# A change to a kernel

A Trainium2 kernel in raw Bass. Each change is traced through the code before it is run; then its result is given, and at the end why.

## The inputs

From the reference program:

~~~python
D_MODEL = 1024
BATCH = 1
SEQ = 1024
DEPTH = 1
DEC_BATCH = 8
DEC_SEQ = 16
PAST_LEN = 512
CHUNK = 64
Q_BLOCK = 128
N_HEADS = 8
QK_NOPE = 64
QK_ROPE = 32
V_HEAD = 64
Q_LORA = 256
KV_LORA = 128
ROPE_THETA = 10000.0
MLA_SCALE = (QK_NOPE + QK_ROPE) ** -0.5
CONV_WIDTH = 512
CONV_K = 3
MIX_WIDTH = N_HEADS * V_HEAD + CONV_WIDTH
IN_WIDTH = Q_LORA + KV_LORA + QK_ROPE + 3 * CONV_WIDTH
SPLITS = [Q_LORA, Q_LORA + KV_LORA, Q_LORA + KV_LORA + QK_ROPE,
          Q_LORA + KV_LORA + QK_ROPE + CONV_WIDTH, Q_LORA + KV_LORA + QK_ROPE + 2 * CONV_WIDTH]
N_MEM = 256
X_HEADS = 4
X_HEAD_DIM = D_MODEL // X_HEADS
X_SCALE = X_HEAD_DIM ** -0.5
N_GROUPS = 4
EXPERTS_PER_GROUP = 8
N_EXPERTS = N_GROUPS * EXPERTS_PER_GROUP
TOP_K = 2
D_EXPERT = 512
MOE_BLOCK = 128
ALPHA = (2 * DEPTH) ** 0.25
BETA = (8 * DEPTH) ** -0.25
LN_EPS = 1e-5
RMS_EPS = 1e-6
kernel_name = "hybrid_mla_shortconv_hiermoe_stream_step"
~~~

The reference program's inputs, by name, type and shape:

~~~text
x_prompt: float32 [1, 1024, 1024]
x_sample: float32 [8, 16, 1024]
cache_kv_latent: float32 [1, 8, 512, 128]
cache_k_rope: float32 [1, 8, 512, 32]
cache_conv: float32 [1, 8, 2, 512]
cache_mem_k: float32 [1, 8, 256, 4, 256]
cache_mem_v: float32 [1, 8, 256, 4, 256]
mem_prompt: float32 [1, 256, 1024]
w_in: float32 [1, 1024, 1952]
q_norm_g: float32 [1, 256]
kv_norm_g: float32 [1, 128]
w_uq: float32 [1, 256, 768]
w_ukv: float32 [1, 128, 1024]
conv_w: float32 [1, 3, 512]
w_out: float32 [1, 1024, 1024]
ln1_g: float32 [1, 1024]
ln1_b: float32 [1, 1024]
w_xq: float32 [1, 1024, 1024]
w_xk: float32 [1, 1024, 1024]
w_xv: float32 [1, 1024, 1024]
w_xo: float32 [1, 1024, 1024]
ln2_g: float32 [1, 1024]
ln2_b: float32 [1, 1024]
w_router_group: float32 [1, 1024, 4]
b_router_group: float32 [1, 4]
w_router_expert: float32 [1, 1024, 32]
b_router_expert: float32 [1, 4, 8]
w_exp_gate: float32 [1, 32, 1024, 512]
w_exp_up: float32 [1, 32, 1024, 512]
w_exp_down: float32 [1, 32, 512, 1024]
ln3_g: float32 [1, 1024]
ln3_b: float32 [1, 1024]
~~~

## The kernel

This version passes the check below. Parts that the changes do not touch are left out, as marked.

~~~python
import concourse.bass as bass
from concourse import mybir
from contextlib import ExitStack, contextmanager
def consts_table():
    import numpy as np
    p = np.arange(128)
    ident = np.eye(128, dtype=np.float32)
    tri = (p[:, None] < p[None, :]).astype(np.float32)
    ones = np.ones((128, 128), np.float32)
    half = 16
    inv = (np.float32(10000.0) ** (-np.arange(half, dtype=np.float32) / np.float32(half))).astype(np.float32)
    rope = np.zeros((128, 9, 64), np.float32)
# ... lines 13 to 21 left out
class Count:
    def __init__(self, name):
        self.name, self.fixed, self.local, self.turn = name, 0, 0, None
    def next(self, by=1):
        self.local += by
        return by
    def value(self):
        own = self.fixed + self.local
        return own if self.turn is None else own + self.turn[0] * self.turn[1]
# ... lines 31 to 36 left out
def encoder_layer_kernel(nc, A, O):
    f32, f32r, i32, u32 = mybir.dt.float32, mybir.dt.float32r, mybir.dt.int32, mybir.dt.uint32
    ALU, ACT, AX = mybir.AluOpType, mybir.ActivationFunctionType, mybir.AxisListType
    ds = bass.ds
    P, D, NT, PT = 128, 1024, 9, 8
    NB, ROWS, PAST = 8, 16, 512
    H, DN, DR, DV = 8, 64, 32, 64
    HW = DN + DR
    QL, KL, CW = 256, 128, 512
    INW = QL + KL + DR + 3 * CW
    XH, XD, MEM = 4, 256, 256
# ... lines 48 to 50 left out
    MLA_SCALE, X_SCALE = float(HW) ** -0.5, float(XD) ** -0.5
# ... lines 52 to 54 left out
    FAR = -1e30
# ... lines 56 to 73 left out
    def by_rows(name):
        return A[name].rearrange("l (k p) n -> p (l k) n", p=P)
# ... lines 76 to 89 left out
    with ctx:
        def sb(name, shape, dt=f32):
            return ctx.enter_context(nc.sbuf_tensor(name, shape, dt))[tuple(slice(None) for _ in shape)]
        def sem(name):
            return ctx.enter_context(nc.semaphore(name))
        tables = sb("tables", [P, 3 * P + NT * 64 + P + 2 * NT])
        ident, tri, ones = (tables[:, i * P:(i + 1) * P] for i in range(3))
# ... lines 97 to 127 left out
        ARENA, ROUNDED = 47872, 30720
# ... lines 129 to 132 left out
        LOWS, LAST_LOW = 39168 + 2 * D, 7 * 2 * INW + INW
        x_low = []
# ... lines 135 to 139 left out
        rounded = sb("rounded", [P, ROUNDED], f32r)
        beside = sb("beside", [P, ARENA - ROUNDED])
        mixTs = beside[:, 46336 - ROUNDED:46336 - ROUNDED + 4 * P].rearrange("p (k c) -> p k c", k=4)
        def area(at, *dims):
            n = 1
            for d in dims:
                n *= d
            assert at + n <= ARENA, (at, dims)
            got, names = arena[:, at:at + n], "abc"[:len(dims)]
            if len(dims) == 1:
                return got
            return got.rearrange(f"p ({' '.join(names)}) -> p {' '.join(names)}",
                                 **{c: d for c, d in zip(names, dims)})
        def pair(at, *dims):
            n = 1
            for d in dims:
                n *= d
            return [area(at + u * n, *dims) for u in (0, 1)]
        WA, KEEP = 0, 3 * KT * D
        memkT = area(KEEP + 2304, KT, MEM)
        memv = area(KEEP + 4352, 2, D)
        ATT = KEEP + 6400
        attn = area(KEEP + 2304, PT, H * DV)
        w_ukv = area(31232, H, DN + DV)
        latT = area(32256, NT * P)
        krTs = area(33408, P)
        VAL = ATT + 4096
        value = area(VAL, PT, H * DV)
        WORK = VAL + 4096
        mem, memT, memk = area(37120, 2, D), area(39168, 2, KT, P), area(41216, 2, D)
        memv_first, memkT_first = area(39168, 2, D), area(37120, KT, MEM)
        w_xk, w_xv = area(15616, KT, D), area(23808, KT, D)
        def high(c):
            return rounded[:, c * 2 * D:c * 2 * D + D]
        def low(c):
            return rounded[:, c * 2 * D + D:(c + 1) * 2 * D]
        w_in_high = [rounded[:, k * 2 * INW:k * 2 * INW + INW] for k in range(KT)]
        w_in_low = [rounded[:, k * 2 * INW + INW:(k + 1) * 2 * INW] for k in range(KT - 1)] + [w_in_last]
# ... lines 178 to 191 stand in the diff
        wukT, ctxT = area(VAL, H, P), area(VAL + 2048, H, P)
        qabs, qTs = area(VAL + 1024, NB, H, ROWS), area(VAL + 3072, NB, H, ROWS)
        latTb, krTb, p_b = pair(32256, PAST), pair(41216, PAST), [area(at, PAST + ROWS) for at in (WA + 17472, 42240)]
        w_out_raw = [below[:, 8192 + k * D:8192 + (k + 1) * D] for k in range(KT)]
        ring = [below[:, at:at + D] for at in (16384, 17408, 18432, 19456)]
        ring += [beside[:, at - ROUNDED:at - ROUNDED + D] for at in (41216, 42240)]
        wq_raw = [(ring[k % 6], *((0, 112) if k < 6 else (k - 5, 32))) for k in range(KT)]
        wo_raw = [(ring[k % 4], *((3, 80) if k < 4 else (k - 4, (128, 48, 48, 96)[k - 4]))) for k in range(KT)]
        rows_hi, rows_lo = ([rounded[:, 20480 + u * 2048 + half * D:20480 + u * 2048 + half * D + D] for u in (0, 1)] for half in (0, 1))
        x1T = rounded[:, 20480:24576].rearrange("p (u s k c) -> p s k u c", u=2, s=2, k=KT)
        gain1, shift1 = area(KEEP, D), area(KEEP + D, D)
        xr, res = pair(VAL, D), pair(VAL + 2048, D)
        cv0, cv1 = area(VAL + 8192, 4, CW), area(39168, 4, CW)
# ... lines 205 to 228 left out
        at = [36864]
# ... lines 230 to 243 left out
        at[0] = 47360
# ... lines 245 to 257 left out
        gain3, shift3 = area(WA + 9 * D, D), area(WA + 10 * D, D)
        yk = [area(WA + (11 + 2 * t) * D, 2, D) for t in range(NT)]
# ... lines 260 to 263 left out
        T = [ctx.enter_context(nc.psum_tensor(f"T{u}", [P, 1024], f32)) for u in (0, 1)]
# ... lines 265 to 275 stand in the diff
        sumsq_ready, rrms_ready, gates_ready = (sem(n) for n in ("sumsq_ready", "rrms_ready", "gates_ready"))
# ... lines 277 to 279 left out
        gb_out, lat_out, u_out, q_out = ([sem(f"{n}{u}") for u in (0, 1)] for n in ("gb_out", "lat_out", "u_out", "q_out"))
# ... lines 281 to 286 stand in the diff
        sq_in, sq_ps, sq_ready, wukT_ready = (sem(n) for n in ("sq_in", "sq_ps", "sq_ready", "wukT_ready"))
# ... lines 288 to 335 left out
        def _(sp):
            for u in (0, 1):
                sp.sem_inc(gb_out[u], 16)
                sp.sem_inc(lat_out[u], 32)
                sp.sem_inc(u_out[u], 16)
                sp.sem_inc(q_out[u], 16)
            sp.dma_start(ident, A["tables"][:, 0:P]).then_inc(mem_in, 16)
# ... lines 343 to 349 stand in the diff
            load_w_in(0)
            load_w_in(1)
            sp.dma_start(tables[:, P:], A["tables"][:, P:]).then_inc(consts_in, 16)
# ... lines 353 to 355 left out
            for dst, src in ((q_gain, A["q_norm_g"]), (kv_gain, A["kv_norm_g"]), (b_router[:, 0:NG], A["b_router_group"]),
                             (b_router[:, NG:], A["b_router_expert"].rearrange("l g e -> l (g e)"))):
                sp.dma_start(dst, src.to_broadcast([P, dst.shape[1]])).then_inc(consts_in, 16)
            sp.dma_start(w_router[:, :, 0:NG], by_rows("w_router_group")).then_inc(consts_in, 16)
            sp.dma_start(w_router[:, :, NG:], by_rows("w_router_expert")).then_inc(consts_in, 16)
# ... lines 361 to 364 left out
            sp.dma_start(mem_k_out, memk).then_inc(mem_out, 16)
# ... lines 366 to 371 stand in the diff
            sp.dma_start(memkT_dram, memkT_first.rearrange("p k c -> p (k c)")).then_inc(mem_out, 16)
            sp.wait_ge(mem_ps, 8)
# ... lines 374 to 380 stand in the diff
                for t, u, n in tiles:
                    sp.wait_ge(gates_ready, t + 1)
                    sp.dma_start(gb_dram[ds(t * P, P), :], gbs[u]).then_inc(gb_out[u], 16)
                for t, u, n in tiles:
                    sp.wait_ge(norm_done, t + 1)
                    sp.dma_start(tokens(lat_p, lat_s, t), ckvn[u]).then_inc(lat_out[u], 16)
                    sp.dma_start(tokens(kr_p, kr_s, t), krpad[u][:, DN:]).then_inc(lat_out[u], 16)
                for t, u, n in tiles:
                    sp.wait_ge(u_ready, t + 1)
                    if isinstance(t, int) and t == PT:
                        for b in range(NB):
                            sp.dma_start(us_dram[b, 2:, :], us[u][b * ROWS:(b + 1) * ROWS, :]).then_inc(edge_out, 16)
                        sp.sem_inc(u_out[u], 16)
                    else:
                        sp.dma_start(u_dram[ds(t * P + 2, P), :], us[u]).then_inc(u_out[u], 16)
                for t, u, n in tiles:
                    sp.wait_ge(q_turned, t + 1)
                    sp.dma_start(q_dram[ds(t * P, P), :], qrow[u]).then_inc(q_out[u], 16)
            with sp.Fori(0, 3) as j:
                for t, u, n in two(j):
                    sp.wait_ge(xT_ps, t + 1)
                    sp.dma_start(x_a[u], x_p[ds((t + 2) * P, P), :]).then_inc(x_in[u], 16)
                store_rows(two(j))
            sp.wait_ge(xT_ps, 7)
# ... lines 405 to 418 stand in the diff
                sp.wait_ge(lat_out[u], 32 + 32 * uses)
                sp.wait_ge(u_out[u], 16 + 16 * uses)
                sp.wait_ge(gb_out[u], 16 + 16 * uses)
            sp.wait_ge(conv_ps, NT)
# ... lines 423 to 431 stand in the diff
                sp.dma_start(w_out_raw[k], w_out_rows[:, k, :]).then_inc(win_lo_in, 16)
            sp.dma_start(q_s, q_dram[PT * P:, :].rearrange("p (h c) -> p h c", h=H)).then_inc(sq_in, 16)
            sp.dma_start(lat_all, cache_lat).then_inc(cache_in[0], 16)
            sp.dma_start(lat_new[0:ROWS, :, :], lat_s.rearrange("(b r) c -> r b c", r=ROWS)).then_inc(sq_in, 16)
            sp.wait_ge(edge_out, 16 * (2 + NB))
            sp.dma_start(conv_p, u_dram[PT * P:PT * P + 2, :]).then_inc(edge_out, 16)
# ... lines 438 to 444 stand in the diff
                w = (t + 1) % 2
# ... lines 446 to 466 left out
            for dst, name in ((gain1, "ln1_g"), (shift1, "ln1_b")):
                sp.dma_start(dst, A[name].to_broadcast([P, D])).then_inc(ln_in, 16)
# ... lines 469 to 491 left out
            sp.dma_start(gain2, A["ln2_g"].to_broadcast([P, D])).then_inc(ln_in, 16)
# ... lines 493 to 566 left out
            sp.dma_start(gain3, A["ln3_g"].to_broadcast([P, D])).then_inc(ln_in, 16)
            sp.dma_start(shift3, A["ln3_b"].to_broadcast([P, D])).then_inc(ln_in, 16)
# ... lines 569 to 577 left out
            sp.wait_ge(edge_out, 16 * (4 + NB))
# ... lines 579 to 583 left out
        def _(pe):
            pe.sem_inc(ctx_ps, 2)
# ... lines 586 to 602 left out
            for k in range(KT):
                if k % 2 == 0:
                    pe.wait_ge(ring_in[k // 2], 16)
                for c in (0, 1):
# ... lines 607 to 613 stand in the diff
                transposes(out, memk[:, c, :], KT).then_inc(mem_ps, 1)
# ... lines 615 to 620 left out
            pe.wait_ge(mem_dve, 3)
# ... lines 622 to 628 stand in the diff
                    if u == 1:
                        pe.wait_ge(mem_act, 4)
                    for x, parts in ((x_high[u], (w_in_high, w_in_low)), (x_low[u], (w_in_high,))):
                        if x is x_low[u]:
# ... lines 633 to 641 left out
                for t, u, n in tiles:
# ... lines 643 to 649 left out
                    got.then_inc(conv_ps, 1)
                for t, u, n in tiles:
# ... lines 652 to 654 left out
                    nc.tensor.transpose(M[u][0:HW, 3 * P:4 * P], krpad[u], ident).then_inc(cT_ps, 1)
                for t, u, n in tiles:
                    pe.wait_ge(cqT_ready, t + 1)
                    pe.wait_ge(u_ready, t + 1)
                    for dst, c in ((M[u][:, 512:896], 0), (T[u][:, 0:384], 384)):
                        for k in (0, 1):
                            got = nc.tensor.matmul(dst, cqT[u][:, k, :], w_uq[:, k, c:c + 384], start=(k == 0), stop=(k == 1))
# ... lines 662 to 665 left out
            project(two(PT // 2 - 1))
# ... lines 667 to 677 stand in the diff
                dst = (T[0], M[0])[half]
                for i in range(4):
# ... lines 680 to 700 stand in the diff
                i = ORDER[n]
                pe.wait_ge(pT_ready, g + 2)
                pe.wait_ge(o_done, g + 1)
                o = M[1][:, (n % 2) * 512:(n % 2) * 512 + DV]
# ... lines 705 to 720 stand in the diff
                h, n = divmod(g, PT)
                pe.wait_ge(exp_done, g + 3)
# ... lines 723 to 734 stand in the diff
                    turn_queries(h + 1, 1)
# ... lines 736 to 740 left out
            for h in range(H):
                got = nc.tensor.transpose(M[0][0:HW, h * P:(h + 1) * P], q_s[:, h, :], ident)
            got.then_inc(sq_ps, 1)
            for h in range(H):
                got = nc.tensor.transpose(T[0][0:DN, h * P:(h + 1) * P], w_ukv[:, h, 0:DN], ident)
            got.then_inc(sq_ps, 1)
            pe.wait_ge(sq_ready, 1)
            pe.wait_ge(wukT_ready, 1)
# ... lines 749 to 755 stand in the diff
                for c in range(4):
                    nc.tensor.transpose(T[1][:, c * P:(c + 1) * P], lat_all[:, b, c * P:(c + 1) * P], ident)
                for c in range(4):
                    at = (4 * b + c) * DR
                    got = nc.tensor.transpose(T[1][0:HW, 512 + c * P:512 + (c + 1) * P], kr_all[:, at:at + HW], ident)
                got.then_inc(latb_ps, 1)
            def cache_scores(b):
# ... lines 763 to 769 left out
                nc.tensor.matmul(M[u][:, 0:PAST], q_rope, krTb[u][0:HW, :], start=False, stop=True).then_inc(sb_ps, 1)
            def turn_probs_of(b):
# ... lines 772 to 775 left out
                nc.tensor.transpose(T[0][0:ROWS, 512:512 + P], p_b[b % 2][:, PAST:], ident).then_inc(pTb_ps, 1)
            def weigh_cache(b):
# ... lines 778 to 781 left out
                nc.tensor.matmul(M[u][:, 0:P], lat_new[0:ROWS, b, :], pT_b[u][0:ROWS, 4, :], start=False, stop=True).then_inc(ctx_ps, 1)
# ... lines 783 to 799 left out
            pe.wait_ge(ctx_done, 2 + NB)
# ... lines 801 to 1147 left out
        def _(act):
            act.sem_inc(q_rows, 2)
            act.sem_inc(exp_done, 2)
# ... lines 1151 to 1172 left out
            def project(tiles):
# ... lines 1174 to 1180 left out
                for t, u, n in tiles:
                    act.wait_ge(conv_ps, t + 1)
                    act.wait_ge(u_out[u], 16 * n + 16)
                    nc.scalar.copy(us[u], T[u][:, 512:1024]).then_inc(gates_ready, 1)
                for t, u, n in tiles:
                    act.wait_ge(cT_ps, t + 1)
                    nc.scalar.copy(cqT[u].rearrange("p k c -> p (k c)"), M[u][:, 0:2 * P]).then_inc(cqT_ready, 1)
# ... lines 1188 to 1196 stand in the diff
                    nc.scalar.copy(qrow[u][:, 0:384], M[u][:, 512:896])
# ... lines 1198 to 1205 left out
            for u, uses in ((0, 5), (1, 4)):
                act.wait_ge(q_out[u], 16 + 16 * uses)
                act.wait_ge(lat_out[u], 32 + 32 * uses)
                act.wait_ge(u_out[u], 16 + 16 * uses)
# ... lines 1210 to 1229 stand in the diff
            act.wait_ge(sq_ps, 1)
            nc.scalar.mul(qTs[0:HW], M[0][0:HW, :].rearrange("p (h b r) -> p b h r", h=H, b=NB), MLA_SCALE).then_inc(sq_ready, 1)
            def turn_cache(b):
# ... lines 1233 to 1237 left out
                nc.scalar.copy(krTb[u][DN:HW, :], T[1][DN:HW, 512:1024]).then_inc(latb_ready, 1)
            def probs_turned(b):
                act.wait_ge(pTb_ps, b + 1)
                nc.scalar.copy(pT_b[b % 2][:, 0:4, :].rearrange("p c q -> p (c q)"), T[0][:, 0:512])
                nc.scalar.copy(pT_b[b % 2][0:ROWS, 4, :], T[0][0:ROWS, 512:512 + P]).then_inc(pTb_ready, 1)
            turn_cache(0)
            act.wait_ge(sq_ps, 3)
            nc.scalar.copy(qabs, M[1][:, :].rearrange("p (h b r) -> p b h r", h=H, b=NB)).then_inc(sq_ready, 1)
            turn_cache(1)
            act.wait_ge(win_lo_in, 16 + 16 * KT)
# ... lines 1248 to 1261 left out
            for t in range(NT):
# ... lines 1263 to 1268 left out
                if t == 5:
                    act.wait_ge(conv_ready, PT - 1)
                    for b in range(NB):
                        for k in range(3):
                            nc.scalar.dma_start(cv1[b * ROWS:(b + 1) * ROWS, k, :], us_dram[b, k:k + ROWS, :]).then_inc(conv_in[1], 16)
# ... lines 1274 to 1474 left out
        def _(dve):
            step = Count("dve")
            dve.sem_inc(o_done, 2)
            dve.sem_inc(pT_ready, 1)
            dve.sem_inc(ctx_done, 2)
            dve.sem_inc(logits_done, 2)
            def take_low(out, x, highs):
                return nc.vector.tensor_tensor(out, x, highs.bitcast(f32), ALU.subtract)
            def split_w_in(chunks):
                for k in chunks:
                    dve.wait_ge(w_high, k + 1)
                    take_low(w_in_low[k], w_in_raw[k % 3][0], w_in_high[k]).then_inc(w_low, 1)
            def turn_x(tiles):
                for t, u, n in tiles:
                    dve.wait_ge(xT_ready, t + 1)
                    take_low(x_low[u], T[u][:, :], x_high[u]).then_inc(xT_low, 1)
# ... lines 1491 to 1499 left out
            dve.wait_ge(mem_out, 16)
# ... lines 1501 to 1507 stand in the diff
                msin = rope[:, ds(t, 1), DR:DR + half].to_broadcast([P, heads, half])
                sin = rope[:, ds(t, 1), DR + half:].to_broadcast([P, heads, half])
                a, b = rot
                nc.vector.tensor_tensor(a, x, cos, ALU.mult)
                nc.vector.tensor_tensor(b[:, :, 0:half], x[:, :, half:], msin, ALU.mult)
                nc.vector.tensor_tensor(b[:, :, half:], x[:, :, 0:half], sin, ALU.mult).then_inc(dve_step, step.next())
                dve.wait_ge(dve_step, step.value())
                return a, b
            def project(tiles):
                for t, u, n in tiles:
                    dve.wait_ge(rrms_ready, t + 1)
# ... lines 1519 to 1522 left out
                    nc.vector.tensor_tensor(krpad[u][:, DN:].rearrange("p (h c) -> p h c", h=1), a, b, ALU.add).then_inc(norm_done, 1)
                for t, u, n in tiles:
# ... lines 1525 to 1530 stand in the diff
                    nc.vector.tensor_tensor(x, a, b, ALU.add).then_inc(q_turned, 1)
            with dve.Fori(0, PT // 2 - 1) as j, step.loop(j, 4, PT // 2 - 1):
                project(two(j))
                turn_x(two(j + 1))
# ... lines 1535 to 1548 stand in the diff
                s = g % 2
# ... lines 1550 to 1557 stand in the diff
                h, n = divmod(g, PT)
                s, i = n % 2, ORDER[n]
                dve.wait_ge(pT_ps, g + 1)
                nc.vector.tensor_copy(prT[s][:, 0:i + 1, :].rearrange("p i c -> p (i c)"), M[0][:, 0:(i + 1) * P]).then_inc(pT_ready, 1)
# ... lines 1562 to 1572 stand in the diff
            scale_rows(PT * H - 1)
            dve.wait_ge(sq_ps, 2)
            nc.vector.tensor_copy(wukT[0:DN, :, :].rearrange("p h c -> p (h c)"), T[0][0:DN, :]).then_inc(wukT_ready, 1)
            dve.wait_ge(sq_ready, 2)
            def cache_context(b):
                dve.wait_ge(ctx_ps, b + 3)
                nc.vector.tensor_copy(ctxT[:, :, b * ROWS:(b + 1) * ROWS], M[b % 2][:, 0:P].rearrange("p (h r) -> p h r", h=H)).then_inc(ctx_done, 1)
            for b in range(NB):
                u = b % 2
                dve.wait_ge(sb_ps, b + 1)
                nc.vector.tensor_reduce(negmax[u][:, 0:1], M[u][:, 0:PAST + ROWS], AX.X, ALU.max, negate=True).then_inc(sb_negmax, 1)
                dve.wait_ge(sb_exp, b + 1)
                nc.vector.reciprocal(rinv[u][:, 0:1], rsum[u][:, 0:1]).then_inc(dve_step, step.next())
                dve.wait_ge(dve_step, step.value())
                nc.vector.tensor_scalar(p_b[u], p_b[u], rinv[u][:, 0:1], None, ALU.mult).then_inc(sb_p, 1)
# ... lines 1588 to 1590 left out
                take_low(low(b), w_out_raw[b], high(b)).then_inc(w_low, 1)
            cache_context(NB - 1)
            dve.wait_ge(consts_in, 16 * 11)
            def add_rows(n, u, x, r):
# ... lines 1595 to 1597 left out
                nc.vector.bn_stats(stats[u][:, 6:12], r[u][:, 512:]).then_inc(dve_step, step.next())
                dve.wait_ge(dve_step, step.value())
                dve.sem_inc(waited, 1)
                nc.vector.bn_aggr(moments[u][:, :], stats[u][:, :]).then_inc(var_ready, 1)
            def norm_rows(n, u, x, r, gain, shift):
                dve.wait_ge(var_ready, n + 1)
                nc.vector.scalar_tensor_tensor(r[u], r[u], moments[u][:, 0:1], gain, ALU.subtract, ALU.mult).then_inc(dve_step, step.next())
                dve.wait_ge(dve_step, step.value())
                dve.wait_ge(rstd_ready, n + 1)
                return nc.vector.scalar_tensor_tensor(x[u], r[u], rstd[u][:, 0:1], shift, ALU.mult, ALU.add)
            def mix_low(t):
                u = t % 2
                dve.wait_ge(rows_high, t + 1)
                if t < PT:
                    take_low(rows_lo[u], T[u][:, :], rows_hi[u]).then_inc(rows_low, 1)
                else:
                    take_low(rows_lo[u][:, 0:512], mixTs.rearrange("p k c -> p (k c)"), rows_hi[u][:, 0:512])
                    take_low(rows_lo[u][:, 512:], T[u][:, 512:], rows_hi[u][:, 512:]).then_inc(rows_low, 1)
# ... lines 1616 to 1628 left out
            def turn_x1(t, n):
                dve.wait_ge(rows_high, NT + n + 1)
                take_low(x1T[:, 1, :, t % 2, :], T[t % 2 if t > 1 else 1 - t][:, :].rearrange("p (k c) -> p k c", k=KT), x1T[:, 0, :, t % 2, :]).then_inc(rows_low, 1)
# ... lines 1632 to 1883 left out
            def centre_gain(p):
                u, t = p % 2, SEQ[p]
                then(nc.vector.tensor_scalar(meanof[u], moments[u][:, 0:1], -1.0 / D, None, ALU.mult))
                nc.vector.scalar_tensor_tensor(yk[t][:, 1, :], xl[t], meanof[u], M[0][:, :], ALU.add, ALU.mult).then_inc(dve_step, step.next())
# ... lines 1888 to 1904 left out
            dve.wait_ge(dve_step, step.value())
# ... lines 1906 to 1910 left out
        def _(pool):
            step = Count("pool")
            nc.gpsimd.memset(minus_half[:, :], -0.5)
# ... lines 1914 to 1921 stand in the diff
                pool.wait_ge(pool_step, step.value())
                return nc.gpsimd.tensor_tensor(out, x, minus_half[:, 0:x.shape[1]], ALU.pow)
            def latents(tiles):
                for t, u, n in tiles:
                    pool.wait_ge(sumsq_ready, t + 1)
                    inverse_root(rrms[u][:, :], sumsq[u][:, :], RMS_EPS).then_inc(rrms_ready, 1)
# ... lines 1928 to 1939 stand in the diff
                cv = (cv0, cv1)[w]
                pool.wait_ge(conv_in[w], 64 * (t // 2 + 1) if t < PT else 64 * 4 + 16 * (3 * NB + 1))
# ... lines 1942 to 1946 left out
                got.then_inc(pool_step, step.next())
                pool.wait_ge(pool_step, step.value())
                nc.gpsimd.tensor_tensor(out, cv[:, 0, :], cv[:, 1, :], ALU.add).then_inc(pool_step, step.next())
                pool.wait_ge(pool_step, step.value())
                nc.gpsimd.tensor_tensor(out, out, cv[:, 2, :], ALU.add).then_inc(pool_step, step.next())
                pool.wait_ge(pool_step, step.value())
# ... lines 1953 to 1963 left out
            def out_low(t):
                pool.wait_ge(rows_high, 2 * NT + t + 1)
                nc.gpsimd.tensor_tensor(rows_lo[t % 2], oT[:, t, :, :].rearrange("p k c -> p (k c)"), rows_hi[t % 2].bitcast(f32),
                                        ALU.subtract).then_inc(o_low, 1)
# ... lines 1968 to 1980 left out
            def gather(column, u):
                pool.sem_inc(waited, 1)
# ... lines 1983 to 1985 left out
            def scatter(b, column, u):
                pool.wait_ge(ye_rows, b + 1)
                pool.sem_inc(waited, 1)
# ... lines 1989 to 2034 left out
def kernel(**inputs):
# ... lines 2036 to 2046 left out
    ins["tables"] = nc.dram_tensor("in_tables", arrays["in_tables"].shape, _mybir.dt.float32, kind="ExternalInput").ap()
# ... lines 2048 to 2052 left out
~~~

## The check

Each version is built for the chip and then run in the instruction-level simulator with its race detector on. The run must end, and the outputs must be finite and agree with the reference within bounds. A version can fail by a data race, a semaphore race, a deadlock, NaN or inf, wrong values, a read of memory that it has not written, or a refusal by the build. The simulator fills memory that was never written with NaN and refuses most reads of bytes that still belong to an earlier tile.

## Change 1, to the kernel above

~~~diff
--- before.py
+++ after.py
@@ -178,14 +178,20 @@
         w_in_raw = [(beside[:, at - ROUNDED:at - ROUNDED + INW], slot) for at, slot in ((43648, 0), (45600, 1), (32000, 2))]
         assert LOWS == WORK + 2 * D
         w_uq, x_a, qrow, cqT = area(33536, 2, H * HW), pair(35072, D), pair(37120, H * HW), pair(38656, 2, P)
-        kT, gbs, us = pair(WORK, D), pair(40192, CW), pair(46720, CW)
+        krT, gbs, us = area(WORK, D), pair(40192, CW), pair(46720, CW)
         q_gain, kv_gain = area(43264, QL), area(43264 + QL, KL)
         rot_q = [(area(o, H, DR), area(o + H * DR, H, DR)) for o in (43648, 44160)]
         cqn, ckvn, krpad, sq_junk = pair(44672, QL), pair(45184, KL), pair(45440, HW), area(45632, QL)
         rot_k = [(area(o, 1, DR), area(o + DR, 1, DR)) for o in (45888, 45952)]
-        qh, wk = pair(WA + 16384, PT, HW), pair(WA + 17920, DN)
-        q_first, wk_first = area(LOWS + D, PT, HW), area(LOWS + D + PT * HW, DN)
-        qT, pr, prT = pair(WORK + 2048, D), pair(WORK + 4096, D), pair(WORK + 6144, PT, P)
+        qh, q_first = pair(WA + 16384, PT, HW), area(LOWS + D, PT, HW)
+        pr, prT = pair(WORK + 4096, D), pair(WORK + 6144, PT, P)
+        kT_hi, kT_lo, qT_hi, qT_lo = ([rounded[:, at + u * D:at + (u + 1) * D] for u in (0, 1)] for at in (0, 2 * D, 4 * D, 6 * D))
+        SEEN = HW + PT
+        latT_side, krT_side = (beside[:, at - ROUNDED:at - ROUNDED + PT * P] for at in (32256, WORK))
+        w_ukv_side = beside[:, 31232 - ROUNDED:31232 - ROUNDED + H * (DN + DV)].rearrange("p (h c) -> p h c", h=H)
+        latT_hi, latT_lo = (rounded[:, at:at + PT * P] for at in (KEEP, KEEP + D))
+        wv_hi, wv_lo = (rounded[:, at:at + H * DV] for at in (KEEP + 2304, KEEP + 2304 + H * DV))
+        wk_hi, wk_lo = (x_low[0][:, at:at + H * DN] for at in (0, H * DN))
         kr_all = area(WA + 16384, DN + NB * 4 * DR)
         lat_all, lat_new = area(WA + 18048, NB, 4 * KL), area(WA + 22144, NB, KL)
         q_s, pT_b = area(WA + 23168, H, HW), pair(WA + 23168, 5, P)
@@ -265,11 +271,11 @@
         M = [ctx.enter_context(nc.psum_tensor(f"M{u}", [P, 1024], f32)) for u in (0, 1)]
         gate_ps = [M[0][:, 0:512], T[1][:, 512:1024]]
         consts_in, mem_in = sem("consts_in"), sem("mem_in")
-        wxv_in, win_lo_in, win_hi_in = sem("wxv_in"), sem("win_lo_in"), sem("win_hi_in")
+        win_lo_in, win_hi_in = sem("win_lo_in"), sem("win_hi_in")
         mem_ps, mem_act, mem_dve, mem_out = sem("mem_ps"), sem("mem_act"), sem("mem_dve"), sem("mem_out")
         dve_step, pool_step = sem("dve_step"), sem("pool_step")
         waited = sem("waited")
-        pads_zero = sem("pads_zero")
+        pads_ready = sem("pads_ready")
         x_in = [sem(f"x_in{u}") for u in (0, 1)]
         xT_ps, xT_ready = sem("xT_ps"), sem("xT_ready")
         latent_ps, conv_ps = sem("latent_ps"), sem("conv_ps")
@@ -281,6 +287,7 @@
         edge_out = sem("edge_out")
         value_ps, value_ready = sem("value_ps"), sem("value_ready")
         head_in = [sem(f"head_in{u}") for u in (0, 1)]
+        att_high = sem("att_high")
         qT_ps, kT_ps, qT_ready, kT_ready = (sem(n) for n in ("qT_ps", "kT_ps", "qT_ready", "kT_ready"))
         s_ps, negmax_ready, exp_done, pT_ps, pT_ready, o_ps, o_done = (
             sem(n) for n in ("s_ps", "negmax_ready", "exp_done", "pT_ps", "pT_ready", "o_ps", "o_done"))
@@ -343,7 +350,7 @@
             sp.dma_start(mem, mem_rows).then_inc(mem_in, 16)
             for q in range(4):
                 sp.dma_start(w_xk[:, 2 * q:2 * q + 2, :], by_rows("w_xk")[:, 2 * q:2 * q + 2, :]).then_inc(ring_in[q], 16)
-            sp.dma_start(w_xv, by_rows("w_xv")).then_inc(wxv_in, 16)
+            sp.dma_start(w_xv, by_rows("w_xv")).then_inc(win_hi_in, 16)
             def load_w_in(k):
                 raw, slot = w_in_raw[k % 3]
                 sp.dma_start(raw, w_in_rows[:, k, :]).then_inc(raw_in[slot], 16)
@@ -366,6 +373,7 @@
             sp.wait_ge(w_low, 5)
             load_w_in(7)
             sp.wait_ge(w_low, 6)
+            sp.wait_ge(win_hi_in, 16)
             sp.dma_start(w_uq, by_rows("w_uq")).then_inc(win_hi_in, 16)
             sp.wait_ge(mem_out, 16)
             sp.wait_ge(mem_dve, 4)
@@ -374,7 +382,7 @@
             sp.dma_start(w_ukv, A["w_ukv"].rearrange("l p (h c) -> p (l h) c", h=H)).then_inc(win_lo_in, 16)
             sp.wait_ge(mem_act, 4)
             sp.dma_start(mem_v_out, memv_first).then_inc(mem_out, 16)
-            sp.wait_ge(pads_zero, 1)
+            sp.wait_ge(pads_ready, 1)
             sp.dma_start(u_dram[0:2, :], zero_row).then_inc(edge_out, 16)
             sp.dma_start(us_dram[:, 0:2, :], cache_conv).then_inc(edge_out, 16)
             def store_rows(tiles):
@@ -405,14 +413,12 @@
             sp.dma_start(x_a[0], x_s).then_inc(x_in[0], 16)
             store_rows(two(3))
             q_heads = q_dram[0:PT * P, :].rearrange("(i p) c -> p i c", p=P)
-            w_ukv_cols = A["w_ukv"].rearrange("l p c -> (l p) c")
-            def load_head(h, q, w):
+            def load_head(h, q):
                 sp.dma_start(q, q_heads[:, :, h * HW:(h + 1) * HW]).then_inc(head_in[h % 2], 16)
-                sp.dma_start(w, w_ukv_cols[:, h * (DN + DV):h * (DN + DV) + DN]).then_inc(head_in[h % 2], 16)
             for u in (0, 1):
                 sp.wait_ge(q_out[u], 16 + 16 * 4)
             sp.wait_ge(conv_ps, PT)
-            load_head(0, q_first, wk_first)
+            load_head(0, q_first)
             store_rows(LAST_TILE)
             for u, uses in ((0, 5), (1, 4)):
                 sp.wait_ge(q_out[u], 16 + 16 * uses)
@@ -423,9 +429,9 @@
             sp.dma_start(shift2, A["ln2_b"].to_broadcast([P, D])).then_inc(consts_in, 16)
             for k in range(3):
                 sp.dma_start(conv_w[:, k, :], A["conv_w"][0, k:k + 1, :].to_broadcast([P, CW])).then_inc(consts_in, 16)
-            load_head(1, qh[1], wk[1])
-            sp.wait_ge(head_in[0], 32)
-            load_head(2, qh[0], wk[0])
+            load_head(1, qh[1])
+            sp.wait_ge(head_in[0], 16)
+            load_head(2, qh[0])
             sp.wait_ge(win_lo_in, 16)
             w_out_rows, w_xq_rows, w_xo_rows = by_rows("w_out"), by_rows("w_xq"), by_rows("w_xo")
             for k in range(KT):
@@ -438,7 +444,7 @@
             sp.dma_start(conv_s, us_dram[:, ROWS:, :]).then_inc(edge_out, 16)
             for h in range(3, H):
                 sp.wait_ge(kT_ps, 2 * (h - 2) + 2)
-                load_head(h, qh[h % 2], wk[h % 2])
+                load_head(h, qh[h % 2])
             sp.wait_ge(kT_ps, 2 * H)
             sp.dma_start(kr_all[:, DN:].rearrange("p (b c) -> p b c", b=NB), cache_kr).then_inc(cache_in[1], 16)
             def load_conv(t):
@@ -607,7 +613,7 @@
                     for c0, c1 in BOTH:
                         got = nc.tensor.matmul(M[c][:, c0:c1], memT[:, c, k, :], w_xk[:, k, c0:c1], start=(k == 0), stop=(k == KT - 1))
             got.then_inc(mem_ps, 2)
-            pe.wait_ge(wxv_in, 16)
+            pe.wait_ge(win_hi_in, 16)
             product(T[0], memT[:, 0, :, :], w_xv, BOTH).then_inc(mem_ps, 1)
             pe.wait_ge(mem_dve, 2)
             for c, out in ((0, T[1]), (1, M[0])):
@@ -622,7 +628,7 @@
             turn_x(two(0))
             product(M[1], memT[:, 1, :, :], w_xv, BOTH).then_inc(mem_ps, 1)
             pe.wait_ge(mem_dve, 4)
-            pe.wait_ge(win_hi_in, 16)
+            pe.wait_ge(win_hi_in, 32)
             def project(tiles):
                 for t, u, n in tiles:
                     pe.wait_ge(xT_ready, t + 1)
@@ -667,11 +673,14 @@
             turn_x(LAST_TILE)
             project(LAST_TILE)
             pe.wait_ge(q_rows, 2 + NT)
-            pe.wait_ge(win_lo_in, 16)
+            pe.wait_ge(att_high, 2)
+            pe.wait_ge(kT_ready, 2)
             for c, dst in enumerate((T[0], T[1], M[0], M[1])):
                 for i in (0, 1):
-                    got = nc.tensor.matmul(dst[:, i * 512:(i + 1) * 512], latT[:, (2 * c + i) * P:(2 * c + i + 1) * P],
-                                           w_ukv[:, :, DN:], start=True, stop=True)
+                    tile = slice((2 * c + i) * P, (2 * c + i + 1) * P)
+                    nc.tensor.matmul(dst[:, i * 512:(i + 1) * 512], latT_hi[:, tile], wv_hi, start=True, stop=False)
+                    nc.tensor.matmul(dst[:, i * 512:(i + 1) * 512], latT_hi[:, tile], wv_lo, start=False, stop=False)
+                    got = nc.tensor.matmul(dst[:, i * 512:(i + 1) * 512], latT_lo[:, tile], wv_hi, start=False, stop=True)
                 got.then_inc(value_ps, 1)
             def turn_queries(h, half):
                 q = qh[h % 2] if h else q_first
@@ -680,21 +689,26 @@
                     got = nc.tensor.transpose(dst[0:HW, 512 + i * P:512 + (i + 1) * P], q[:, 4 * half + i, :], ident)
                 got.then_inc(qT_ps, 1)
             def keys(h, c):
-                nc.tensor.matmul(T[1][0:DN, 512:], wk[h % 2] if h else wk_first, latT[:, c * 512:(c + 1) * 512], start=True, stop=True).then_inc(kT_ps, 1)
+                out, head, rows = T[1][0:DN, 512:], slice(h * DN, (h + 1) * DN), slice(c * 512, (c + 1) * 512)
+                nc.tensor.matmul(out, wk_hi[:, head], latT_hi[:, rows], start=True, stop=False)
+                nc.tensor.matmul(out, wk_hi[:, head], latT_lo[:, rows], start=False, stop=False)
+                nc.tensor.matmul(out, wk_lo[:, head], latT_hi[:, rows], start=False, stop=True).then_inc(kT_ps, 1)
             def scores(g):
                 h, n = divmod(g, PT)
                 u, i = h % 2, ORDER[n]
                 pe.wait_ge(exp_done, g + 1)
                 if n == 0:
                     pe.wait_ge(qT_ready, 2 * h + 1)
-                    pe.wait_ge(kT_ready, 2 * h + 1)
+                    pe.wait_ge(kT_ready, 4 + 2 * h + 1)
                 if n == 1:
                     pe.wait_ge(qT_ready, 2 * h + 2)
-                    pe.wait_ge(kT_ready, 2 * h + 2)
+                    pe.wait_ge(kT_ready, 4 + 2 * h + 2)
+                q = slice(i * P, (i + 1) * P)
                 for c in range(0, (i + 1) * P, 512):
                     c1 = min(c + 512, (i + 1) * P)
-                    got = nc.tensor.matmul(T[n % 2][:, c:c1], qT[u][0:HW, i * P:(i + 1) * P], kT[u][0:HW, c:c1],
-                                           start=True, stop=True)
+                    nc.tensor.matmul(T[n % 2][:, c:c1], qT_hi[u][0:SEEN, q], kT_hi[u][0:SEEN, c:c1], start=True, stop=False)
+                    nc.tensor.matmul(T[n % 2][:, c:c1], qT_hi[u][0:HW, q], kT_lo[u][0:HW, c:c1], start=False, stop=False)
+                    got = nc.tensor.matmul(T[n % 2][:, c:c1], qT_lo[u][0:HW, q], kT_hi[u][0:HW, c:c1], start=False, stop=True)
                 got.then_inc(s_ps, 1)
             def weigh_values(g):
                 h, n = divmod(g, PT)
@@ -705,16 +719,21 @@
                 for c in range(i + 1):
                     got = nc.tensor.matmul(o, prT[n % 2][:, c, :], value[:, c, h * DV:(h + 1) * DV], start=(c == 0), stop=(c == i))
                 got.then_inc(o_ps, 1)
-            pe.wait_ge(head_in[0], 32)
+            pe.wait_ge(head_in[0], 16)
             pe.wait_ge(value_ready, 1)
             turn_queries(0, 0)
+            pe.wait_ge(att_high, 3)
+            pe.wait_ge(kT_ready, 3)
             pe.wait_ge(value_ready, 2)
             keys(0, 0)
             pe.wait_ge(value_ready, 3)
             turn_queries(0, 1)
-            pe.wait_ge(kT_ready, 1)
+            pe.wait_ge(kT_ready, 4 + 1)
             keys(0, 1)
             pe.wait_ge(value_ready, 4)
+            pe.wait_ge(att_high, 4)
+            pe.wait_ge(kT_ready, 4)
+            pe.wait_ge(pads_ready, 3)
             scores(0)
             scores(1)
             for g in range(PT * H):
@@ -723,12 +742,12 @@
                 pe.wait_ge(pT_ready, g + 1)
                 transposes(M[0], pr[n % 2], ORDER[n] + 1).then_inc(pT_ps, 1)
                 if n == 6 and h + 1 < H:
-                    pe.wait_ge(kT_ready, 2 * (h + 1) + 1)
+                    pe.wait_ge(kT_ready, 4 + 2 * (h + 1) + 1)
                     keys(h + 1, 1)
                 if g + 2 < PT * H:
                     scores(g + 2)
                 if n == 4 and h + 1 < H:
-                    pe.wait_ge(head_in[(h + 1) % 2], 32 * ((h + 1) // 2) + 32)
+                    pe.wait_ge(head_in[(h + 1) % 2], 16 * ((h + 1) // 2) + 16)
                     keys(h + 1, 0)
                 if n == 5 and h + 1 < H:
                     turn_queries(h + 1, 0)
@@ -749,7 +768,7 @@
             pe.wait_ge(o_done, 2 + PT * H)
             pe.wait_ge(cache_in[0], 16)
             pe.wait_ge(cache_in[1], 16)
-            pe.wait_ge(pads_zero, 2)
+            pe.wait_ge(pads_ready, 4)
             def turn_cache(b):
                 if b > 0:
                     pe.wait_ge(latb_ready, b)
@@ -1188,9 +1207,15 @@
                     if isinstance(t, int) and t == PT:
                         nc.scalar.copy(latT[:, PT * P:], M[u][:, 2 * P:3 * P])
                         nc.scalar.copy(krTs[0:HW, :], M[u][0:HW, 3 * P:4 * P])
+                        act.wait_ge(conv_ps, NT)
+                        nc.scalar.copy(latT_hi, latT_side).then_inc(att_high, 1)
+                        act.wait_ge(win_lo_in, 16)
+                        nc.scalar.copy(wv_hi.rearrange("p (h c) -> p h c", h=H), w_ukv_side[:, :, DN:]).then_inc(att_high, 1)
+                        nc.scalar.copy(wk_hi.rearrange("p (h c) -> p h c", h=H), w_ukv_side[:, :, 0:DN]).then_inc(att_high, 1)
+                        nc.scalar.copy(kT_hi[0][DN:HW, :], krT_side[DN:HW, :]).then_inc(att_high, 1)
                     else:
                         nc.scalar.copy(latT[:, ds(t * P, P)], M[u][:, 2 * P:3 * P])
-                        nc.scalar.copy(kT[0][DN:HW, ds(t * P, P)], M[u][DN:HW, 3 * P:4 * P])
+                        nc.scalar.copy(krT[DN:HW, ds(t * P, P)], M[u][DN:HW, 3 * P:4 * P])
                 for t, u, n in tiles:
                     act.wait_ge(q_ps, t + 1)
                     act.wait_ge(q_out[u], 16 * n + 16)
@@ -1210,20 +1235,29 @@
                 act.wait_ge(gb_out[u], 16 + 16 * uses)
             act.wait_ge(edge_out, 16 * (2 + NB))
             act.wait_ge(q_rows, 2 + NT)
-            nc.scalar.copy(kT[1][DN:HW, :], kT[0][DN:HW, :])
             for c, src in enumerate((T[0], T[1], M[0], M[1])):
                 act.wait_ge(value_ps, c + 1)
                 nc.scalar.copy(value[:, 2 * c:2 * c + 2, :].rearrange("p i c -> p (i c)"), src[:, :]).then_inc(value_ready, 1)
             def queries_scaled(h):
                 for half, src in enumerate((T[0], M[0])):
                     act.wait_ge(qT_ps, 2 * h + half + 1)
-                    nc.scalar.mul(qT[h % 2][0:HW, half * 512:half * 512 + 512], src[0:HW, 512:], MLA_SCALE).then_inc(qT_ready, 1)
+                    nc.scalar.mul(qT_hi[h % 2][0:HW, half * 512:half * 512 + 512], src[0:HW, 512:], MLA_SCALE).then_inc(att_high, 1)
+            def keys_high(h, c):
+                act.wait_ge(kT_ps, 2 * h + c + 1)
+                nc.scalar.copy(kT_hi[h % 2][0:DN, c * 512:(c + 1) * 512], T[1][0:DN, 512:]).then_inc(att_high, 1)
+            act.wait_ge(qT_ps, 1)
+            keys_high(0, 0)
             queries_scaled(0)
+            keys_high(0, 1)
             for g in range(PT * H):
                 h, n = divmod(g, PT)
                 w = (ORDER[n] + 1) * P
+                if n == 6 and h + 1 < H:
+                    keys_high(h + 1, 0)
                 if n == 7 and h + 1 < H:
                     queries_scaled(h + 1)
+                if n == 0 and h > 0:
+                    keys_high(h, 1)
                 act.wait_ge(negmax_ready, g + 1)
                 nc.scalar.activation(pr[n % 2][:, 0:w], T[n % 2][:, 0:w], ACT.Exp, bias=negmax[n % 2][:, 0:1],
                                      scale=1.0, accum_out=rsum[n % 2][:, 0:1]).then_inc(exp_done, 1)
@@ -1501,7 +1535,7 @@
             turn_x(two(0))
             split_w_in(range(5, KT))
             dve.wait_ge(consts_in, 16 * 7)
-            dve.wait_ge(pads_zero, 1)
+            dve.wait_ge(pads_ready, 1)
             def turn_rows(t, x, heads, rot):
                 half = DR // 2
                 cos = rope[:, ds(t, 1), 0:DR].to_broadcast([P, heads, DR])
@@ -1525,6 +1559,12 @@
                     dve.wait_ge(gates_ready, t + 1)
                     nc.vector.tensor_tensor(us[u], T[u][:, 0:CW], us[u], ALU.mult).then_inc(u_ready, 1)
                 for t, u, n in tiles:
+                    if isinstance(t, int) and t == PT:
+                        dve.wait_ge(att_high, 1)
+                        take_low(latT_lo, latT_side, latT_hi).then_inc(kT_ready, 1)
+                        dve.wait_ge(att_high, 2)
+                        take_low(wv_lo.rearrange("p (h c) -> p h c", h=H), w_ukv_side[:, :, DN:], wv_hi.rearrange("p (h c) -> p h c", h=H)).then_inc(kT_ready, 1)
+                for t, u, n in tiles:
                     dve.wait_ge(q_rows, t + 3)
                     x = qrow[u].rearrange("p (h c) -> p h c", h=H)[:, :, DN:]
                     a, b = turn_rows(t, x, H, rot_q[u])
@@ -1535,14 +1575,23 @@
             project(two(PT // 2 - 1))
             turn_x(LAST_TILE)
             project(LAST_TILE)
-            def keys_out(h, c):
-                dve.wait_ge(kT_ps, 2 * h + c + 1)
-                nc.vector.tensor_copy(kT[h % 2][0:DN, c * 512:(c + 1) * 512], T[1][0:DN, 512:]).then_inc(kT_ready, 1)
+            dve.wait_ge(att_high, 3)
+            take_low(wk_lo.rearrange("p (h c) -> p h c", h=H), w_ukv_side[:, :, 0:DN], wk_hi.rearrange("p (h c) -> p h c", h=H)).then_inc(kT_ready, 1)
+            dve.wait_ge(att_high, 4)
+            take_low(kT_lo[0][DN:HW, :], krT_side[DN:HW, :], kT_hi[0][DN:HW, :]).then_inc(kT_ready, 1)
+            def keys_low(h, c):
+                dve.wait_ge(att_high, 4 + 4 * h + 3 * c + 1)
+                cols = slice(c * 512, (c + 1) * 512)
+                take_low(kT_lo[h % 2][0:DN, cols], T[1][0:DN, 512:], kT_hi[h % 2][0:DN, cols]).then_inc(kT_ready, 1)
+            def queries_low(h):
+                for half, src in enumerate((T[0], M[0])):
+                    dve.wait_ge(att_high, 4 + 4 * h + half + 2)
+                    cols = slice(half * 512, (half + 1) * 512)
+                    nc.vector.scalar_tensor_tensor(qT_lo[h % 2][0:HW, cols], src[0:HW, 512:], MLA_SCALE, qT_hi[h % 2][0:HW, cols].bitcast(f32),
+                                                   ALU.mult, ALU.subtract).then_inc(qT_ready, 1)
             def row_max(g):
                 s, w = g % 2, (ORDER[g % PT] + 1) * P
                 dve.wait_ge(s_ps, g + 1)
-                nc.vector.memset(T[s][0:64, w - 64:w], FAR).then_inc(dve_step, step.next())
-                dve.wait_ge(dve_step, step.value())
                 nc.vector.tensor_reduce(negmax[s][:, 0:1], T[s][:, 0:w], AX.X, ALU.max, negate=True).then_inc(negmax_ready, 1)
             def scale_rows(g):
                 h, n = divmod(g, PT)
@@ -1550,8 +1599,9 @@
                 dve.wait_ge(o_ps, g + 1)
                 nc.vector.tensor_scalar(attn[:, ORDER[n], h * DV:(h + 1) * DV], M[1][:, s * 512:s * 512 + DV], rinv[s][:, 0:1],
                                         None, ALU.mult).then_inc(o_done, 1)
-            keys_out(0, 0)
-            keys_out(0, 1)
+            keys_low(0, 0)
+            queries_low(0)
+            keys_low(0, 1)
             row_max(0)
             row_max(1)
             for g in range(PT * H):
@@ -1562,11 +1612,12 @@
                 dve.wait_ge(o_done, g + 1)
                 nc.vector.reciprocal(rinv[s][:, 0:1], rsum[s][:, 0:1]).then_inc(dve_step, step.next())
                 if n == 6 and h + 1 < H:
-                    keys_out(h + 1, 1)
+                    queries_low(h + 1)
+                    keys_low(h + 1, 1)
                 if g + 2 < PT * H:
                     row_max(g + 2)
                 if n == 4 and h + 1 < H:
-                    keys_out(h + 1, 0)
+                    keys_low(h + 1, 0)
                 if g > 0:
                     scale_rows(g - 1)
             dve.wait_ge(dve_step, step.value())
@@ -1914,8 +1965,8 @@
             nc.gpsimd.memset(zero_row[:, :], 0.0)
             pool.wait_ge(w_low, KT)
             nc.gpsimd.memset(krpad[0][:, 0:DN], 0.0)
-            nc.gpsimd.memset(krpad[1][:, 0:DN], 0.0).then_inc(pads_zero, 1)
-            pool.wait_ge(pads_zero, 1)
+            nc.gpsimd.memset(krpad[1][:, 0:DN], 0.0).then_inc(pads_ready, 1)
+            pool.wait_ge(pads_ready, 1)
             def inverse_root(out, x, eps):
                 pool.sem_inc(waited, 1)
                 nc.gpsimd.tensor_scalar(x, x, eps, None, ALU.add).then_inc(pool_step, step.next())
@@ -1928,12 +1979,27 @@
             with pool.Fori(0, PT // 2) as j, step.loop(j, 2, PT // 2):
                 latents(two(j))
             latents(LAST_TILE)
+            pool.wait_ge(conv_ps, NT)
+            pool.wait_ge(rrms_ready, NT)
+            own = ident[HW:SEEN, HW:SEEN].unsqueeze(2).to_broadcast([PT, PT, 64])
+            for u in (0, 1):
+                q_side, k_side = (x[u][HW:SEEN, :].rearrange("p (t s c) -> p t s c", t=PT, s=2) for x in (qT_hi, kT_hi))
+                for side, half, far in ((q_side, 0, 1.0), (k_side, 1, FAR)):
+                    nc.gpsimd.memset(side[:, :, 1 - half, :].bitcast(f32), 0.0).then_inc(pool_step, step.next())
+                    pool.wait_ge(pool_step, step.value())
+                    nc.gpsimd.tensor_scalar(side[:, :, half, :], own, far, None, ALU.mult).then_inc(pool_step, step.next())
+                    pool.wait_ge(pool_step, step.value())
+            pool.sem_inc(pads_ready, 1)
+            pool.wait_ge(att_high, 4)
+            nc.gpsimd.tensor_copy(kT_hi[1][DN:HW, :], krT_side[DN:HW, :]).then_inc(pool_step, step.next())
+            pool.wait_ge(pool_step, step.value())
+            nc.gpsimd.tensor_tensor(kT_lo[1][DN:HW, :], krT_side[DN:HW, :], kT_hi[1][DN:HW, :].bitcast(f32), ALU.subtract).then_inc(pads_ready, 1)
             pool.wait_ge(kT_ps, 2 * H)
             pool.wait_ge(o_done, 2 + PT * H)
             nc.gpsimd.memset(kr_all[:, 0:DN], 0.0)
             for u in (0, 1):
                 got = nc.gpsimd.memset(krTb[u][0:DN, :], 0.0)
-            got.then_inc(pads_zero, 1)
+            got.then_inc(pads_ready, 1)
             pool.wait_ge(consts_in, 16 * 11)
             def convolve(t):
                 w = (t + 1) % 2
~~~

### Trace

1. Hunks in order.
- Layout: `krT` replaces `kT`. `kT_hi/kT_lo/qT_hi/qT_lo` sit at 0..8191 of `rounded`. `latT_hi/lo` are at 24576 and 25600, `wv_hi/lo` at 26880 and 27392, `wk_hi/lo` in `x_low[0]`.
- Semaphores: `wxv_in` folds into `win_hi_in`, `pads_zero` becomes `pads_ready`, `att_high` is new.
- SP: waits `win_hi_in` 16 before `w_uq`. `load_head` makes one DMA, so `head_in` moves by 16.
- PE: values, keys and scores become three matmuls each. The first score matmul reads 104 partitions. Waits are renumbered.
- ACT: makes high parts on `att_high`.
- DVE: makes low parts on `kT_ready`/`qT_ready`. `row_max` loses its `memset` and its `dve_step` wait.
- Pool: writes mask rows 96..103 and the rope rows of `kT_hi[1]`/`kT_lo[1]`, and increments `pads_ready`.

2. Does any new buffer land on live bytes? KEEP = 24576, WORK = 39168, LOWS = 41216. The q/k splits end at 8192, where `w_out_raw` begins, and `qh` begins at 16384. `latT_hi/lo` end at 26624, below `attn` at 26880. `wv_hi/lo` (26880..27904) lie inside `attn`, whose first write, `scale_rows(0)`, waits `o_ps`, after the value matmuls in PE order. The old `w_in` bytes are released by `act.wait_ge(conv_ps, NT)` and `pool.wait_ge(conv_ps, NT)`. The `x_low` allocation lines are left out; `LOWS` suggests 41216, and `krTb` there is zeroed only after `kT_ps` 16. No overlap is visible.

3. `win_hi_in`: `w_xv` gives 16, SP waits for it, then `w_uq` gives 32. PE waits 16, then 32, so no early part-increment of the second DMA can satisfy the first wait. `head_in[0]` gets 16 for head 0, SP waits 16, head 2 gives 32, and PE waits `16*(h//2)+16`. The counts agree.

4. `att_high`: `latT_hi` 1, `wv_hi` 2, `wk_hi` 3, `kT_hi[0]` rope 4. Head 0: `keys_high(0,0)` 5, queries 6 and 7, `keys_high(0,1)` 8. DVE waits 5; 6, 7; 8. Head 1: ACT gives 9 at n=6, 10 and 11 at n=7, 12 at the next n=0; DVE waits `4+4+1` = 9, 10, 11, 12. `kT_ready` has four setup increments, then 5 and 6 for head 0, matching PE's `4 + 2*h + 1`.

5. Can the head change deadlock? PE iteration 4 issues `keys(1,0)`. DVE issues `row_max(5)` in iteration 3, before `keys_low(1,0)` in iteration 4, so ACT gets past exp(5) and reaches `keys_high(1,0)`. PE iteration 5 turns both query halves. ACT scales them before exp(7). DVE iteration 6 takes `queries_low(1)`, then waits 12. ACT reaches that after exp(7), whose maximum came in DVE iteration 5, and PE issued `keys(1,1)` before its `scores` wait. The cycle does not close. Startup works too: ACT needs `kT_ps` 1, then `qT_ps` 2, both issued before PE waits for `kT_ready` 5.

6. PSUM: ACT and DVE both read `T[1][0:DN, 512:]`, but DVE waits for ACT's increment. The next `keys` waits `kT_ready`, and `scores` n=1 waits both second halves. `ORDER` is left out; the waits of the old schedule require n=0 and n=5..7 to stay in the first 512 columns. The new DVE reads of `T[0]` and `M[0]` at 512 are then closed by `qT_ready` at n=0 and n=1.

7. The mask: `ident[96:104, 96:104]` is an 8x8 identity. In row t the queries carry 1 at columns t*128..t*128+63 and the keys carry FAR at t*128+64..t*128+127. The product adds FAR exactly where `memset(T[s][0:64, w-64:w], FAR)` wrote. The correction products use only 0:HW. Pool start partition 96 is shared by source and destination. `pads_ready` runs 1, 2, 3, 4; PE waits 3 before `scores(0)` and 4 before the cache. The zero rows are written through a float32 bitcast; the Trainium skill does not say whether an f32r matmul objects.

8. Operands: `take_low` and `scalar_tensor_tensor` read one PSUM input and one SBUF input. The rope-row subtraction starts both SBUF inputs at partition 64. ACT's read of tile 7's `latT` copy follows `conv_ps` NT, which appears to depend on tile 8's later `xT_ready`, though ACT's lines for that are not printed.

9. Which accesses did the removed `dve_step` wait order? Old iteration 0: `reciprocal(rinv[0])` increments the step, then `row_max(2)` does its memset and waits for `step.value()`, which includes the reciprocal. `scale_rows(0)` in iteration 1 reads `rinv[0]` as a pointer scalar. Now `row_max` waits only on `s_ps`.

10. Does another wait replace it? Middle trip, g=20: iteration 21 waits `o_done` 22. With the initial 2, that is `scale_rows(19)` finished, issued after reciprocal(20), so DVE's FIFO order covers it. Last trip: the explicit `dve.wait_ge(dve_step, step.value())` precedes `scale_rows(63)`. First trip, g=0: iteration 0 issues copy(0), reciprocal(0), `row_max(2)`, and no `scale_rows`. Iteration 1 waits `o_done` 2, already given by `dve.sem_inc(o_done, 2)`.

11. The other waits before `scale_rows(0)`:
- `pT_ps` 2: transposes(1) needs exp(1) and `pT_ready` 2. The latter is copy(0), before reciprocal(0).
- `s_ps` 4: scores(3) needs `exp_done` 4, that is exp(1), which needs `negmax_ready` 2, before the loop.
- `o_ps` 1: `weigh_values(0)` needs `pT_ready` 2 and `o_done` 1.

None observes reciprocal(0) or a later DVE instruction. `negmax_ready` 3 would, but only exp(2) waits for it. In the printed lines the write of `rinv[0]` and its read have no completion edge.

12. Does engine order suffice? The Trainium skill's VectorE page says the DRAIN does not make a same-engine read-after-write safe, and that a statistic used as the next op's scalar can be stale. It also says one intervening op removes the measured effect; here copy(1), reciprocal(1) and `row_max(3)` intervene, so the value is probably right. A detector based on semaphores would still see an unordered pair. Most other printed DVE read-after-writes use `dve_step` for this.

13. Weighing: layout, counts, mask and head handover close. The one access without an ordering line is `rinv[0]` from reciprocal(0) to `scale_rows(0)`, present on every schedule. The f32r zero rows are a smaller build doubt. The forecast is a reported data race; the uncertainty is whether the detector accepts intervening instructions on the same engine as order.

Verdict before the run: it fails with a data race (chance of passing: 35 in 100).

### Result

The version read memory that it had not written, or went out of bounds.

~~~text
RuntimeError: Attempt to read data for sbuf tensor beside (id: 56) accessed memory that's potentially conflicting with
  - arena (line 129, 
~~~

## Trying a fix

The message refuses a read through `beside` (id 56) because its bytes conflict with `arena`; the text is cut after `line 129`, which falls in a left-out part. `latT`, `krT` and `w_ukv` are `area` views: ACT writes the first two, a DMA the third. Change 1 reads them as `latT_side`, `krT_side` and `w_ukv_side`, cut from `beside` at the same offsets 32256, 39168 and 31232. The first such read in ACT order is `nc.scalar.copy(latT_hi, latT_side)`, so it is likely the refused one. The writes and these reads must use one handle. Other readers use `latT` and `w_ukv`, so the side names should be `arena` views. Steps 9 to 11 also hold: `rinv[0]` lacks a completion wait, so one goes before `scale_rows(g - 1)`.

~~~diff
--- before.py
+++ after.py
@@ -188,6 +188,6 @@
         kT_hi, kT_lo, qT_hi, qT_lo = ([rounded[:, at + u * D:at + (u + 1) * D] for u in (0, 1)] for at in (0, 2 * D, 4 * D, 6 * D))
         SEEN = HW + PT
-        latT_side, krT_side = (beside[:, at - ROUNDED:at - ROUNDED + PT * P] for at in (32256, WORK))
-        w_ukv_side = beside[:, 31232 - ROUNDED:31232 - ROUNDED + H * (DN + DV)].rearrange("p (h c) -> p h c", h=H)
+        latT_side, krT_side = latT[:, 0:PT * P], krT
+        w_ukv_side = w_ukv
         latT_hi, latT_lo = (rounded[:, at:at + PT * P] for at in (KEEP, KEEP + D))
         wv_hi, wv_lo = (rounded[:, at:at + H * DV] for at in (KEEP + 2304, KEEP + 2304 + H * DV))
@@ -1620,4 +1620,5 @@
                     keys_low(h + 1, 0)
                 if g > 0:
+                    dve.wait_ge(dve_step, step.value())
                     scale_rows(g - 1)
             dve.wait_ge(dve_step, step.value())
~~~

All three sources are then read through the handle that wrote them, at the same addresses and with the same shapes, so this refusal should go. The added wait asks only for increments DVE has already issued, so it cannot deadlock, and it changes no count. What remains is a fault hidden behind the first stop: an overlap with a left-out buffer, a race around the new high and low parts, or the mask rows. Chance of passing: 62 in 100.

The patched version was refused by the build.

~~~text
DOES NOT COMPILE: (TensorTensor: I-12136)Source Kernel "kernel:"File "kernel.py",line 1516 [INTERNAL_ERROR] [NCC_IBIR228] State buffer allocation failed: total size of tensors that need to be allocated in state buffer to execute I-12136 exceeds state buffer per-partition capacity.
Total accessed bytes per partition: 314376
Tensor details:
arena: 191488 Bytes per Partition and total of: 24510464 Bytes in SB
rounded: 122880 Bytes per Partition and total of: 15728640 Bytes in SB
rounded: 122880 Bytes per Partition and total of: 15728640 Bytes in SB
SB partition size: 229376
[cut]
~~~

### A second try, on top of the first

The cause of the first try stands, but its direction was wrong. Aliases each count in full per instruction: `arena` 191488 bytes plus `rounded` 122880 is 314368, with the total given as 314376, over 229376. Line 1516 is, by counting, the body of `take_low`, whose output and highs lie in `rounded`. So the sources must be `beside`, and their writes too. ACT can write tiles 0 to 7 through `latT_side` and `krT_side`; the new-row part of `latT` stays in `arena`. `w_ukv` has two readers: the splits, and the PE transposes of the cache phase, likely also a left-out product with `ctxT`; while `ctxT` stays an `arena` view, `arena` has to serve that product, since `arena` plus `beside` (68608) is over the limit too. This patch gives it a first load through `beside` and, after `kT_ps` 16, a second through `arena`.

~~~diff
--- before.py
+++ after.py
@@ -188,6 +188,6 @@
         kT_hi, kT_lo, qT_hi, qT_lo = ([rounded[:, at + u * D:at + (u + 1) * D] for u in (0, 1)] for at in (0, 2 * D, 4 * D, 6 * D))
         SEEN = HW + PT
-        latT_side, krT_side = latT[:, 0:PT * P], krT
-        w_ukv_side = w_ukv
+        latT_side, krT_side = (beside[:, at - ROUNDED:at - ROUNDED + PT * P] for at in (32256, WORK))
+        w_ukv_side = beside[:, 31232 - ROUNDED:31232 - ROUNDED + H * (DN + DV)].rearrange("p (h c) -> p h c", h=H)
         latT_hi, latT_lo = (rounded[:, at:at + PT * P] for at in (KEEP, KEEP + D))
         wv_hi, wv_lo = (rounded[:, at:at + H * DV] for at in (KEEP + 2304, KEEP + 2304 + H * DV))
@@ -380,5 +380,5 @@
             sp.dma_start(memkT_dram, memkT_first.rearrange("p k c -> p (k c)")).then_inc(mem_out, 16)
             sp.wait_ge(mem_ps, 8)
-            sp.dma_start(w_ukv, A["w_ukv"].rearrange("l p (h c) -> p (l h) c", h=H)).then_inc(win_lo_in, 16)
+            sp.dma_start(w_ukv_side, A["w_ukv"].rearrange("l p (h c) -> p (l h) c", h=H)).then_inc(win_lo_in, 16)
             sp.wait_ge(mem_act, 4)
             sp.dma_start(mem_v_out, memv_first).then_inc(mem_out, 16)
@@ -447,4 +447,5 @@
                 load_head(h, qh[h % 2])
             sp.wait_ge(kT_ps, 2 * H)
+            sp.dma_start(w_ukv, A["w_ukv"].rearrange("l p (h c) -> p (l h) c", h=H)).then_inc(win_hi_in, 16)
             sp.dma_start(kr_all[:, DN:].rearrange("p (b c) -> p b c", b=NB), cache_kr).then_inc(cache_in[1], 16)
             def load_conv(t):
@@ -761,4 +762,5 @@
                 got = nc.tensor.transpose(M[0][0:HW, h * P:(h + 1) * P], q_s[:, h, :], ident)
             got.then_inc(sq_ps, 1)
+            pe.wait_ge(win_hi_in, 48)
             for h in range(H):
                 got = nc.tensor.transpose(T[0][0:DN, h * P:(h + 1) * P], w_ukv[:, h, 0:DN], ident)
@@ -1215,6 +1217,6 @@
                         nc.scalar.copy(kT_hi[0][DN:HW, :], krT_side[DN:HW, :]).then_inc(att_high, 1)
                     else:
-                        nc.scalar.copy(latT[:, ds(t * P, P)], M[u][:, 2 * P:3 * P])
-                        nc.scalar.copy(krT[DN:HW, ds(t * P, P)], M[u][DN:HW, 3 * P:4 * P])
+                        nc.scalar.copy(latT_side[:, ds(t * P, P)], M[u][:, 2 * P:3 * P])
+                        nc.scalar.copy(krT_side[DN:HW, ds(t * P, P)], M[u][DN:HW, 3 * P:4 * P])
                 for t, u, n in tiles:
                     act.wait_ge(q_ps, t + 1)
~~~

No printed split now mixes `arena` with `rounded`, and every side read matches its writer. The reload starts after `kT_ps` 16, which PE reaches only after `kT_ready` 3 and `att_high` 3, so all split reads of the weights are over; PE waits `win_hi_in` 48 before its transposes. The risks are a left-out reader of the old `latT` tiles, a left-out use of `win_hi_in`, and races among the new parts that neither run reached. Chance of passing: 66 in 100.

The patched version passed the check.

The run confirms that matching writers and readers clears the refusal, and that the second load of `w_ukv` builds and passes; the patched version was not run on a chip. For the refused read the patch only quiets the check: it reaches the same bytes under matching names and loads the same weights a second time. Its price is that load plus the wait on `win_hi_in`. The cut message names no instruction, so which of the side reads was refused first stays an inference. The wait before `scale_rows(g - 1)` was never tested alone and also holds for reciprocal(g). "whose output and highs lie in `rounded`" fails for `wk_lo`, which lies in `x_low[0]`. The `ctxT` product is a guess.

## Why change 1 failed

The rule that decides the case comes from the message: the simulator refuses most reads through one SBUF tensor while the bytes are held by another that overlaps it. Equal columns do not help. Before the change the attention code both wrote and read `latT`, `w_ukv` and `kT[0]` through `arena`, so no second name was involved.

The build shows a second rule that closes the obvious way back. For each instruction it adds the whole size of every SBUF tensor named, even where tensors overlap, and the sum has to fit one partition. The old products were within it because they named `arena` and PSUM. The new splits, except those of the key weights in `x_low[0]`, write into `rounded`, so the source name has to be chosen together with the output's.

On a chip this fault alone would do no harm: the SBUF page describes an operand as a start address and steps, with no tensor name, and the waits on `conv_ps`, `win_lo_in` and `att_high` stand before the reads (not run).

The trace in hindsight. Step 2 went wrong. It compared column ranges and ended with "No overlap is visible", but never asked under which tensor name the bytes are written. Step 1 had left `latT_side`, `krT_side` and `w_ukv_side` out of its list, and step 8 checked operand sources, start partitions and one wait, not the tensor name behind reads such as `take_low`. The first sentence of step 8 is also too wide: the `take_low` calls for `latT_lo`, `wv_lo`, `wk_lo` and the rope rows of `kT_lo[0]` read two SBUF inputs and none from PSUM. Their first input is one of the side views.

The printed code showed the mismatch: `latT = area(32256, NT * P)` against `beside[:, at - ROUNDED:...]` in the new line, with `got = arena[:, at:at + n]` in `area`. Unchanged `w_in_raw` and `mixTs` already use `beside` as a separate name.

Steps 9 to 11 traced a second gap, reciprocal(0) to `scale_rows(0)`, and their counts hold. No run reported it: the first stopped at the refused read, the second at the build, and the patched version has a wait there. A wait for `step.value() - 1` would be enough, since in iteration g the value includes reciprocal(g). Step 13 repeated the error of step 2 by counting the layout as closed, so it ranked this gap first and forecast the wrong kind of failure.

To carry over. When a change adds a view of existing bytes through another overlapping SBUF tensor, trace under which tensor name the bytes to be read were last written, since equal columns do not satisfy this simulator's ownership check, and add up the full sizes of the tensors that each instruction names before choosing the name.
